# A change to a kernel

A Trainium2 kernel in raw Bass for eight cores. Each change is traced through the code before it is run; then its result is given, and at the end why.

## The inputs

From the reference program:

~~~python
D_MODEL = 1024
BATCH = 8
SEQ = 2048
DEPTH = 1
DEC_BATCH = 16
DEC_SEQ = 64
PAST_LEN = 1024
CHUNK = 64
N_HEADS = 16
HEAD_DIM = 64
ATTN_DIM = N_HEADS * HEAD_DIM
CONV_DIM = 1024
CONV_WIDTH = 3
D_FF = 2816
Q_BLOCK = 128
N_MOD = 9
EPS = 1e-6
OFF_Q = 0
OFF_K = OFF_Q + ATTN_DIM
OFF_V = OFF_K + ATTN_DIM
OFF_F = OFF_V + ATTN_DIM
OFF_B = OFF_F + N_HEADS
OFF_C = OFF_B + CONV_DIM
OFF_X = OFF_C + CONV_DIM
OFF_GA = OFF_X + CONV_DIM
OFF_GC = OFF_GA + ATTN_DIM
IN_COLS = OFF_GC + CONV_DIM
MIX_DIM = ATTN_DIM
kernel_name = "fox_shortconv_macaron_adaln_stream"
def setup_inputs(seed: int = 0) -> dict:
    key = jax.random.key(seed)
    ks = jax.random.split(key, 24)
    f32 = jnp.float32
    nrm = lambda k, s, sc: jax.random.normal(k, s, f32) * sc
    gain = lambda k, s: 1.0 + 0.05 * jax.random.normal(k, s, f32)
    return {
        "x_prompt": nrm(ks[0], (BATCH, SEQ, D_MODEL), 1.0),
        "x_sample": nrm(ks[1], (DEC_BATCH, DEC_SEQ, D_MODEL), 1.0),
        "cache_k": nrm(ks[2], (DEPTH, DEC_BATCH, N_HEADS, PAST_LEN, HEAD_DIM), 1.0),
        "cache_v": nrm(ks[3], (DEPTH, DEC_BATCH, N_HEADS, PAST_LEN, HEAD_DIM), 1.0),
        "cache_logf": jax.nn.log_sigmoid(2.5 + jax.random.normal(ks[4], (DEPTH, DEC_BATCH, N_HEADS, PAST_LEN), f32)),
        "state_conv": nrm(ks[5], (DEPTH, DEC_BATCH, CONV_WIDTH - 1, CONV_DIM), 1.0),
        "c_prompt": nrm(ks[6], (BATCH, D_MODEL), 1.0),
        "c_sample": nrm(ks[7], (DEC_BATCH, D_MODEL), 1.0),
        "w_ada": nrm(ks[8], (DEPTH, D_MODEL, N_MOD * D_MODEL), D_MODEL ** -0.5),
        "b_ada": nrm(ks[9], (DEPTH, N_MOD * D_MODEL), 0.02),
        "g_ffn1": gain(ks[10], (DEPTH, D_MODEL)),
        "w_ffn1_in": nrm(ks[11], (DEPTH, D_MODEL, 2 * D_FF), D_MODEL ** -0.5),
        "w_ffn1_out": nrm(ks[12], (DEPTH, D_FF, D_MODEL), D_FF ** -0.5),
        "g_mix": gain(ks[13], (DEPTH, D_MODEL)),
        "w_in": nrm(ks[14], (DEPTH, D_MODEL, IN_COLS), D_MODEL ** -0.5),
        "b_f": jax.random.uniform(ks[15], (DEPTH, N_HEADS), f32, 1.0, 4.0),
        "conv_w": nrm(ks[16], (DEPTH, CONV_WIDTH, CONV_DIM), CONV_WIDTH ** -0.5),
        "w_out": nrm(ks[17], (DEPTH, MIX_DIM, D_MODEL), MIX_DIM ** -0.5),
        "g_ffn2": gain(ks[18], (DEPTH, D_MODEL)),
        "w_ffn2_in": nrm(ks[19], (DEPTH, D_MODEL, 2 * D_FF), D_MODEL ** -0.5),
        "w_ffn2_out": nrm(ks[20], (DEPTH, D_FF, D_MODEL), D_FF ** -0.5),
        "g_final": gain(ks[21], (D_MODEL,)),
    }
~~~

## The kernel

This version passes the check below. Parts that the changes do not touch are left out, as marked.

~~~python
import struct
import numpy as np
import concourse.bass as bass
import concourse.mybir as mybir
from concourse.bass_utils import run_bass_kernel_spmd
from contextlib import ExitStack
F32 = mybir.dt.float32
BF16 = mybir.dt.bfloat16
AF = mybir.ActivationFunctionType
ALU = mybir.AluOpType
NCORES = 8
D = 1024
NT = 2176
# ... lines 14 to 31 left out
def bfpair(v):
    hi = struct.unpack("<I", struct.pack("<f", v))[0] >> 16
    return struct.unpack("<f", struct.pack("<I", hi << 16 | hi))[0]
# ... lines 35 to 45 left out
    def mark(self, key):
        self.count += self.step
        self.value[key] = self.count
        return self.h, self.step
    def at(self, key):
        return self.value[key]
class Lane:
# ... lines 53 to 56 left out
    def wait_ge(self, sig, key):
        if self.dry:
            return
        v = sig.at(key)
        if self.met.get(sig.name, 0) < v:
            self.met[sig.name] = v
            self.e.wait_ge(sig.h, v)
# ... lines 64 to 72 left out
class Ring:
    def __init__(self, add):
        self.add = add
# ... lines 76 to 82 left out
    def pump(self, upto=None):
        while self.at < (len(self.plan) if upto is None else upto):
            key, slot, n = self.plan[self.at]
            prev = self.owner.get(slot)
            if prev is not None and prev not in self.freed:
# ... lines 88 to 90 left out
            self.add("wload", key=key, slot=slot, n=n, after=self.freed.get(prev))
# ... lines 92 to 95 left out
def make_plan():
    plan = []
    def add(k, **kw):
        kw["k"] = k
        plan.append(kw)
# ... lines 101 to 127 left out
    for j_, s_ in ((18, 4), (19, 5), (20, 7), (21, 2)):
        ring.put(("w1i", j_), s_, 2048)
# ... lines 130 to 158 left out
    def n_sq(p, tb, k, on="act", sqf=None):
# ... lines 160 to 168 left out
    def n_stats(p, tb, on_vec=False, lo=0, hi=8):
        if lo == 0:
            nbank[tb] = stat_bank()
        bank = nbank[tb]
        add("stat", p=p, tb=tb, bank=bank, summed=tb in summed, on_vec=on_vec, lo=lo, hi=hi,
            free=list(emptied[bank]) if lo == 0 else [])
        if hi < 8:
            return
        if tb in summed:
# ... lines 178 to 197 left out
    def ffn_in(name, j, tb, banks=None):
# ... lines 199 to 208 left out
    def out_phase(ph, nk, norm=None, p=None, after_x=None, order=ALL, between=None):
        prev = None
        sums_at = (0, 1, 2) if ph == 0 else (ALL if order is MID else (0, 1, 2, 3))
        def stats_of(tb, mo):
            if norm is None:
                return None
            if ph == 1:
                return prev if prev is not None and mo == (1 if tb < 4 else 4) else None
# ... lines 217 to 225 left out
        for tb in order:
# ... lines 227 to 244 left out
            prev = tb
# ... lines 246 to 265 left out
    for tb in (2, 3, 4):
# ... lines 267 to 296 left out
    many = lambda what, lo, hi: [(what, k) for k in range(lo, hi)]
# ... lines 298 to 308 left out
    for tb in range(5):
# ... lines 310 to 333 left out
        for tb in range(5):
# ... lines 335 to 340 left out
    p_banks = [5, 6, 7, 0, 1, 2]
    rot = {"s": 0, "o": 0, "p": 0, "pt": 0, "stg": 0, "stx": 0, "ob": 0}
    def nxt_of(key, lst):
        v_ = lst[rot[key] % len(lst)]
        rot[key] += 1
# ... lines 346 to 363 left out
    def stage(c, tb, what):
        if c == 0 and tb in (2, 3):
            i = rot["stx"]
            rot["stx"] += 1
            i = ("x", i)
        else:
            i = ("g", rot["stg"] % 3)
            rot["stg"] += 1
        prev = stg_prev.get(i)
        stg_prev[i] = (what, c, tb)
        return i, prev
    def proj_units(w, c, g, half, tb, evict, mark=None, last=False):
        box = {}
        cost = 4 * TBS[tb][1] / 512.0
        def u1():
            box["b"] = nxt_of("p", p_banks)
            add("proj", w=w, c=c, g=g, half=half, tb=tb, part=0, bank=box["b"], free=list(emptied[box["b"]]))
        def u2():
            add("proj", w=w, c=c, g=g, half=half, tb=tb, part=1, bank=box["b"], free=[])
            if last:
                ring.done(("in", c, g), ("proj", w, c, tb))
# ... lines 385 to 389 left out
    def k_units(c, tb):
        def evict(b):
            sg, prev = stage(c, tb, "ks")
            add("k_out", c=c, tb=tb, bank=b, sg=sg, prev=prev)
            emptied[b] = [("act", ("ks", c, tb))]
        return proj_units("k", c, 0, 0, tb, evict)
    def v_units(c, tg, last=False):
        tiles = list(range(tg * 4, min(17, tg * 4 + 4)))
        box = {}
        def evict():
            b = box["b"]
            sg, prev = stage(c, tg, "vs")
            add("v_out", c=c, tb=tg, bank=b, sg=sg, prev=prev, nt=len(tiles))
            emptied[b] = [("act", ("vs", c, tg))]
        def fin():
            if last:
                ring.done(("in", c, 0), ("vp", c, tg))
            held.add(box["b"])
            later(1, lambda: (evict(), held.discard(box["b"])))
        def u1():
            box["b"] = nxt_of("p", p_banks)
# ... lines 411 to 420 left out
    def q_units(c, tb, on_act=False):
# ... lines 422 to 436 left out
    def conv_units(c):
        units = []
        for tb in range(5):
            def ev_c(b, tb=tb):
                add("cc_out", c=c, tb=tb, bank=b, prev=conv_prev[0])
# ... lines 442 to 449 left out
            def ev_g(b, tb=tb):
                add("cg_out", c=c, tb=tb, bank=b, first=(c, tb) not in attn_done,
                    prev=(c, tb - 1) if tb else (c - 1, 4))
# ... lines 453 to 462 left out
        for tb in range(5):
# ... lines 464 to 477 left out
    def ob_next():
        x_ = rot["ob"] % 2
        rot["ob"] += 1
        return x_
    def exp_of(n, st, **kw):
        t = st["pt"] = rot["pt"] % 4
        rot["pt"] += 1
        add("exp", n=n, pt=t, bank=st["b"], after=pt_after.get(t), **kw)
        emptied[st["b"]] = [("act", ("exp", n))]
    def prompt_steps(c, qb, hh, obx):
        nt_ = 4 * qb + 4
        steps = []
        box = {}
        for i in range(nt_):
            lo = max(i - 4 * qb, 0) * 128
            st = {}
            def S(i=i, lo=lo, st=st):
                n = st["n"] = new_step(c)
                st["b"] = nxt_of("s", S_BANKS)
                add("S", n=n, c=c, qb=qb, hh=hh, i=i, lo=lo, diag=i >= 4 * qb, bank=st["b"],
                    free=list(emptied[st["b"]]))
            def E(lo=lo, st=st):
                exp_of(st["n"], st, lo=lo, hi=512)
            def V(i=i, lo=lo, st=st):
# ... lines 502 to 504 left out
                add("V", n=st["n"], c=c, qb=qb, hh=hh, i=i, lo=lo, pt=st["pt"], bank=box["o"],
                    free=box["free"] if i == 0 else [])
                pt_after[st["pt"]] = ("V", st["n"])
                if i == nt_ - 1:
# ... lines 509 to 517 left out
            steps.append(((512 - lo) / 512.0 + 0.25, S, E, V))
        return steps
    def sample_steps(c, s, obx):
        steps = []
        box = {}
        for part in range(3):
            st = {}
            def S(part=part, st=st):
                n = st["n"] = new_step(c)
                st["b"] = nxt_of("s", S_BANKS)
                add("SS", n=n, c=c, s=s, part=part, bank=st["b"], free=list(emptied[st["b"]]))
                last_sample[c] = n
            def E(part=part, st=st):
                exp_of(st["n"], st, lo=0, hi=512 if part < 2 else 128)
            def V(part=part, st=st):
                if part == 0:
                    box["o"] = nxt_of("o", O_BANKS)
                    box["free"] = list(emptied[box["o"]])
                add("SV", n=st["n"], c=c, s=s, part=part, pt=st["pt"], bank=box["o"],
                    free=box["free"] if part == 0 else [])
                pt_after[st["pt"]] = ("V", st["n"])
                if part == 2:
# ... lines 540 to 546 left out
            steps.append((1.0 if part < 2 else 0.4, S, E, V))
        return steps
    def transpose_out(c, tb, x_, nt_):
        b = nxt_of("p", p_banks)
        add("tr", c=c, tb=tb, ob=x_, nt=nt_, bank=b, free=list(emptied[b]))
# ... lines 552 to 557 left out
        assert (c, tb) in ga_evicted, (c, tb)
# ... lines 559 to 581 left out
    def f_block(tb):
        bank = nxt_of("p", p_banks)
# ... lines 584 to 589 left out
        def sums_of():
            add("f_sum", tb=tb)
            if tb == 2:
                add("row_in", c=0, part=0)
            if tb == 4:
                add("row_in", c=0, part=1)
        later(1, logits)
        later(4, sums_of)
    def row_loads(c):
        add("row_in", c=c, part=None, after=last_step.get(c - 2))
# ... lines 600 to 602 left out
    add("const_rows", st=0)
    add("kc_rows")
    run_mods(k_units(0, 0), 0)
    cnt["stat"] = 0
    run_mods(v_units(0, 0), 0)
    n_stats(1, 3)
    modq.extend([lambda i=i: n_mod(1, 3, i) for i in range(8)])
    add("vc_rows")
    cache_loads(0)
    f_block(0)
    run_mods(k_units(0, 1), 2)
    f_block(1)
    run_mods(v_units(0, 1), 2)
    f_block(2)
    run_mods(k_units(0, 2), 8)
    run_mods(v_units(0, 2) + q_units(0, 0, True))
    f_block(3)
    run_mods(q_units(0, 1, True))
    f_block(4)
    run_mods(q_units(0, 2, True))
# ... lines 623 to 633 stand in the diff
        xb = {}
        for qb in range(4):
            obx = {}
            for hh in range(2):
                all_steps += [(c,) + s_ for s_ in prompt_steps(c, qb, hh, obx)]
            if qb == 0:
                for s in range(2):
                    all_steps += [(c,) + s_ for s_ in sample_steps(c, s, xb)]
                all_steps.append((c, 0.0, None, None, lambda c=c: (cache_loads(c + 1) if c < 7 else None)))
    side_list = {}
    for c in range(8):
        lst = []
        gaw = [] if c == 0 else ga_wrap(c, 0) + ga_wrap(c, 4)
        lst += gaw + ga_wrap(c, 1)
        if c < 7:
            kvq = kv_units(c + 1)
            for tb in range(5):
                kvq += q_units(c + 1, tb)
            cv = conv_units(c)
            lst += cv[:8] + ga_wrap(c, 2) + cv[8:16] + ga_wrap(c, 3) + cv[16:] + kvq
# ... lines 654 to 660 left out
    wsum = [sum(s_[1] for s_ in all_steps if s_[0] == c) for c in range(8)]
# ... lines 662 to 704 left out
    for tb in (2, 3, 4):
# ... lines 706 to 715 left out
    for tb in MID:
# ... lines 717 to 729 left out
        for tb in range(5 if j < 20 else 4):
# ... lines 731 to 738 left out
    n_stats(3, 4, lo=0, hi=6)
    n_stats(3, 4, lo=6, hi=8)
# ... lines 741 to 744 left out
def build_program():
    plan, slot_of, gates = make_plan()
    nc = bass.Bass("TRN2", target_bir_lowering=False)
    def din(name, shape):
        return nc.dram_tensor(name, list(shape), F32, kind="ExternalInput").ap()
    def dout(name, shape):
        return nc.dram_tensor(name, list(shape), F32, kind="ExternalOutput").ap()
# ... lines 752 to 770 left out
    kTo = dout("kT", [D, NT])
    vo = dout("vo", [D, NT])
    lfo = dout("lf", [16, NT])
    cvo = dout("cvT", [128, 48])
    xs = nc.dram_tensor("xs", [128, XTOT], F32, kind="Internal").ap()
    fd = nc.dram_tensor("fd", [3, 16, NT], BF16, kind="Internal").ap()
    fcd = nc.dram_tensor("fcd", [3, 16, 2, PAST], BF16, kind="Internal").ap()
    with ExitStack() as ctx:
        def sb(name, shape, dt):
            return ctx.enter_context(nc.sbuf_tensor(name, list(shape), dt))
        RX = sb("RX", [128, XTOT], F32)
        H = sb("H", [128, 8, NT], BF16)
        RG = sb("RG", [128, 11 * NT], BF16)
        gv = RG[:, :].rearrange("p (j t) -> p j t", j=11)
        WSALL = sb("wsall", [128, NSLOT * 2048], BF16)
        WS = [WSALL[:, i * 2048:(i + 1) * 2048] for i in range(NSLOT)]
        MOD = sb("MOD", [128, 216], F32)
        DER = sb("DER", [128, 120], F32)
        BADA = sb("BADA", [128, 216], F32)
        G3 = sb("G3", [128, 96], F32)
        ones_bf = sb("ones_bf", [128, 128], BF16)
        ident_bf = sb("ident_bf", [128, 128], BF16)
        maskneg = sb("maskneg", [128, 128], BF16)
        zer_bf = sb("zer_bf", [128, 128], BF16)
        mask2 = sb("mask2", [128, 256], BF16)
        SCR = sb("scr", [128, 4224], BF16)
# ... lines 797 to 802 stand in the diff
        SCT = sb("SCT", [128, 32], F32)
        CVO = sb("CVO", [128, 48], F32)
        BFt = sb("BFt", [16, 1], F32)
        FL = sb("FL", [16, 2], F32)
        REC = sb("REC", [128, 8], F32)
        PB = [ctx.enter_context(nc.psum_tensor("pb%d" % i, [128, 512], F32)) for i in range(8)]
        SQB = [SCR[:, i * 512:(i + 1) * 512] for i in range(8)]
        SQF = [SCR[:, i * 1024:(i + 1) * 1024].bitcast(F32) for i in range(4)]
        SQS = [TW[3 + i][:, 256:512].bitcast(BF16) for i in range(2)]
        SQS.append(sb("sqs2", [128, 512], BF16)[:, :])
        SAB = [TW[3 + i][:, 0:256].bitcast(BF16) for i in range(2)]
        LNT = TW[2]
        ONESF = TW[5]
        T_C, T_CY, T_GC, T_M, T_A = TW[0], TW[1], TW[2], TW[3], TW[4]
        def xt(k, tb):
            n = TBS[tb][1]
            o = XOFF[tb] + k * n
            return RX[:, o:o + n]
        def xblock(tb):
            return slice(XOFF[tb], XOFF[tb] + 8 * TBS[tb][1])
        def rxb(byte_off, nelem):
# ... lines 824 to 828 left out
        CH = 16384
        q_aug = [rxb(0, 2 * NT).rearrange("p (h t) -> p h t", h=2),
                 rxb(2 * CH, 2 * NT).rearrange("p (h t) -> p h t", h=2)]
        v_ext = [rxb(8704, 17 * 132).rearrange("p (i h d) -> p i h d", i=17, h=2),
                 rxb(2 * CH + 8704, 17 * 132).rearrange("p (i h d) -> p i h d", i=17, h=2)]
        k_aug = [rxb(CH, 2 * NT).rearrange("p (h t) -> p h t", h=2),
                 rxb(3 * CH, 2 * NT).rearrange("p (h t) -> p h t", h=2)]
        STG = {("g", i): rxf(CH + 8704 + 2048 * i, 512) for i in range(3)}
        STG.update({("x", i): rxf(3 * CH + 2048 * i, 512) for i in range(4)})
        OB = [rxb(2 * CH + 13312 + 1024 * i, 512).rearrange("p (j f) -> p j f", j=4) for i in range(2)]
        TA = rxf(3 * CH + 8704, NT)
# ... lines 840 to 844 left out
        FFA = RG[0:16, 8 * NT + 2048:8 * NT + 2048 + 4364].bitcast(F32)[:, 2:2 + NT]
        FLFA = rg16(2176, NT)
        FHA = RG[0:16, 6528:6528 + 3 * NT].rearrange("p (r t) -> p r t", r=3)
        mv = RG[:, 0:8 * NT].rearrange("p (k t) -> p k t", k=8)
        PT = [RG[:, 8 * NT + i * 512:8 * NT + (i + 1) * 512] for i in range(4)]
        U = RG[:, 8 * NT + 2048:8 * NT + 2048 + 4364].bitcast(F32)
# ... lines 851 to 905 left out
        pe_done = sem("pe_done")
        act_done = sem("act_done")
        dve_done = sem("dve_done")
        pool_done = sem("pool_done")
# ... lines 910 to 919 left out
        fd_out = [sem("fd0_out", 16), sem("fd_out", 16)]
        lf_out = sem("lf_out", 16)
        row_first = sem("row_first", 16)
        row_rest = sem("row_rest", 16)
        row_in = [sem("row%d_in" % i, 16) for i in range(2)]
# ... lines 925 to 927 left out
        stg_out = {i: sem("stg_%s%d_out" % i, 16) for i in STG}
        y_out = sem("y_out", 16)
        cv_out = sem("cv_out", 16)
        signals = [pe_done, act_done, dve_done, pool_done, c_in, const_in, wf_in, fcd_out, lf_out, row_first, row_rest,
                   kc_in, vst_in, y_out, cv_out, *slot_in, *ada_in, *x_in, *lfc_in, *x_spilled, *fd_out,
                   *row_in, *kcrow_in, *stg_out.values()]
        def tensor_program(pe):
# ... lines 935 to 942 left out
            for t in plan:
                k = t["k"]
                if k == "stat":
                    p, tb, b = t["p"], t["tb"], t["bank"]
                    n = TBS[tb][1]
                    pe.wait_ge(pool_done, "ones")
                    bank_free(t)
                    if t["summed"]:
                        pe.wait_ge(pool_done, ("add", p, tb, 7))
                        ins = mm(PB[b][:, 0:n], lhsT=ones_bf[:], rhs=SQS[SQS_OF[tb]][:, 0:n], start=True, stop=True)
                    else:
# ... lines 954 to 956 left out
                        else:
                            pe.wait_ge(act_done, ("sq", p, tb, t["hi"] - 1))
                        for i in range(t["lo"], t["hi"]):
                            ins = mm(PB[b][:, 0:n], lhsT=ones_bf[:], rhs=SQB[i][:, 0:n], start=i == 0, stop=i == 7)
                    if t["hi"] == 8:
# ... lines 962 to 1034 left out
                elif k == "proj":
# ... lines 1036 to 1041 left out
                    for i in range(4 * t["part"], 4 * t["part"] + 4):
                        ins = mm(PB[b][:, 0:n], lhsT=v[:, t["half"], i, :], rhs=H[:, i, t0:t0 + n],
                                 start=i == 0, stop=i == 7)
                    if t["part"]:
                        ins.then_inc(*pe_done.mark(("proj", t["w"], c, tb)))
                elif k == "vproj":
# ... lines 1048 to 1057 left out
                    if t["end"]:
                        ins.then_inc(*pe_done.mark(("vp", c, tg)))
# ... lines 1060 to 1069 left out
                elif k == "S":
                    c, qb, hh, i, lo, b = t["c"], t["qb"], t["hh"], t["i"], t["lo"], t["bank"]
# ... lines 1072 to 1074 left out
                    if c == 0:
                        pe.wait_ge(act_done, ("q", c, qb))
                        pe.wait_ge(row_first, "k")
                        if qb > 0:
                            pe.wait_ge(row_rest, "k")
                    else:
                        pe.wait_ge(dve_done, ("q", c, qb))
                        pe.wait_ge(row_in[st], ("k", c))
                    bank_free(t)
                    ins = mm(PB[b][:, lo:512], lhsT=k_aug[st][0:68, hh, i * 128:(i + 1) * 128],
                             rhs=q_aug[st][0:68, hh, q0 + lo:q0 + 512], start=True, stop=not t["diag"])
                    if t["diag"]:
                        ins = mm(PB[b][:, lo:lo + 128], lhsT=ident_bf[:], rhs=maskneg[:], start=False, stop=True)
                    ins.then_inc(*pe_done.mark(("S", t["n"])))
                elif k == "V":
                    c, qb, hh, i, lo, b = t["c"], t["qb"], t["hh"], t["i"], t["lo"], t["bank"]
# ... lines 1091 to 1094 left out
                    for j in range(lo // 128, 4):
# ... lines 1096 to 1099 left out
                elif k == "SS":
                    c, s, part, b = t["c"], t["s"], t["part"], t["bank"]
                    qa, ka = q_aug[c % 2], k_aug[c % 2]
                    qc = NPR + SQ * s
                    if c == 0:
                        pe.wait_ge(act_done, ("q", c, 4))
                        pe.wait_ge(row_rest, "k")
                    else:
                        pe.wait_ge(dve_done, ("q", c, 4))
                        pe.wait_ge(row_in[c % 2], ("k", c))
                    bank_free(t)
                    if part < 2:
                        pe.wait_ge(kc_in, c)
                        pe.wait_ge(kcrow_in[s], c)
                        for i in range(4):
                            for hh in range(2):
                                o = (i * 2 + hh) * 64
                                ins = mm(PB[b][:, o:o + 64],
                                         lhsT=kc_aug[0:68, s, hh, (part * 4 + i) * 128:(part * 4 + i + 1) * 128],
# ... lines 1119 to 1127 left out
                elif k == "SV":
                    c, s, part, b = t["c"], t["s"], t["part"], t["bank"]
                    bank_free(t)
                    if part < 2:
                        pe.wait_ge(dve_done, ("vc", c))
                        pe.wait_ge(act_done, ("exp", t["n"]))
                        for i in range(4):
                            ins = mm(PB[b][:, 0:132], lhsT=PT[t["pt"]][:, i * 128:(i + 1) * 128],
                                     rhs=vc_ext[:, s, part * 4 + i, :, :].rearrange("p h d -> p (h d)"),
                                     start=part == 0 and i == 0, stop=False)
# ... lines 1138 to 1151 left out
        def scalar_program(act):
            actv = act.e.activation
            for t in plan:
                k = t["k"]
                if k == "csb":
                    act.wait_ge(c_in, 0)
                    actv(out=CSB[:], in_=CF[:], func=AF.Silu).then_inc(*act_done.mark("csb"))
                elif k == "sq":
# ... lines 1160 to 1169 left out
                    if t["sqf"] is not None:
                        act.wait_ge(pool_done, t["sqf"])
                    actv(out=SQB[i][:, 0:n], in_=xt(i, tb), func=AF.Square).then_inc(*act_done.mark(("sq", p, tb, i)))
                elif k == "sum":
# ... lines 1174 to 1176 left out
                    if t["after"] is not None:
                        act.wait_ge(pool_done, t["after"])
                    actv(out=SQF[t["s"]][:, 0:n], in_=xt(i, tb), func=AF.Square).then_inc(
                        *act_done.mark(("sqf", p, tb, i)))
                elif k == "stat":
                    p, tb, b = t["p"], t["tb"], t["bank"]
                    n = TBS[tb][1]
                    if t["hi"] < 8:
                        continue
                    act.wait_ge(pe_done, ("stat", p, tb))
                    actv(out=LNT[:, 0:n], in_=PB[b][:, 0:n], func=AF.Ln, bias=EPS, scale=1.0 / D).then_inc(
                        *act_done.mark(("ln", p, tb)))
                    act.wait_ge(act_done, ("ln", p, tb))
                    actv(out=rstd_of(p, tb, b), in_=LNT[:, 0:n], func=AF.Exp, scale=-0.5).then_inc(
                        *act_done.mark(("rstd", p, tb)))
                elif k == "mod":
# ... lines 1193 to 1195 left out
                    for (lo, ln_, seq_) in segs(tb):
                        ins = actv(out=H[:, i, t0 + lo:t0 + lo + ln_], in_=TW[t["t"]][:, lo:lo + ln_], func=AF.Identity,
                                   bias=mod_ap(SH_OF[p], i, seq_), scale=1.0)
                    ins.then_inc(*act_done.mark(("mod", p, tb, i)))
                elif k == "final" and t["on_pool"]:
                    tb, i = t["tb"], t["i"]
                    act.wait_ge(dve_done, ("x", 4, tb, i))
                    actv(out=xt(i, tb), in_=xt(i, tb), func=AF.Copy, scale=g3v[:, 3, i, 0:1]).then_inc(
                        *act_done.mark(("gain", tb, i)))
                elif k == "first_out":
                    act.wait_ge(pe_done, ("first", 7))
                    for j in range(2):
                        actv(out=SAB[j][:, 0:512], in_=PB[j][:, 0:512], func=AF.Silu).then_inc(
                            *act_done.mark(("silu", j)))
                elif k == "ffn":
                    n = TBS[t["tb"]][1]
                    n_ = t["n"]
                    act.wait_ge(pe_done, ("ffa", n_))
                    act.wait_ge(dve_done, ("gate", n_ - 2))
                    actv(out=SAB[n_ % 2][:, 0:n], in_=PB[t["ba"]][:, 0:n], func=AF.Silu).then_inc(
                        *act_done.mark(("silu", n_)))
                elif k in ("k_out", "v_out"):
# ... lines 1218 to 1229 stand in the diff
                    if not t["on_act"]:
                        continue
                    c, tb, b = t["c"], t["tb"], t["bank"]
                    t0, n = TBS[tb]
                    act.wait_ge(pe_done, ("proj", "q", c, tb))
                    act.wait_ge(x_spilled[0], 0)
                    for hh in range(2):
                        ins = actv(out=q_aug[c % 2][0:64, hh, t0:t0 + n], in_=PB[b][hh * 64:(hh + 1) * 64, 0:n],
                                   func=AF.Copy, scale=0.125)
                    ins.then_inc(*act_done.mark(("q", c, tb)))
                elif k == "ga_out":
                    c, tb, b = t["c"], t["tb"], t["bank"]
                    t0, n = TBS[tb]
                    act.wait_ge(pe_done, ("proj", "ga", c, tb))
                    if c > 0:
                        act.wait_ge(dve_done, ("go", c - 1, tb))
                    else:
                        act.wait_ge(x_spilled[3], 0)
                        act.wait_ge(x_spilled[4], 0)
                    actv(out=TA[:, t0:t0 + n], in_=PB[b][:, 0:n], func=AF.Tanh, scale=0.5).then_inc(
                        *act_done.mark(("ga", c, tb)))
                elif k == "cc_out":
                    c, tb, b = t["c"], t["tb"], t["bank"]
                    n = TBS[tb][1]
                    act.wait_ge(pe_done, ("proj", "c", c, tb))
                    if t["prev"] is not None:
                        act.wait_ge(dve_done, ("cx", *t["prev"]))
                    actv(out=T_C[:, 0:n], in_=PB[b][:, 0:n], func=AF.Copy).then_inc(*act_done.mark(("cc", c, tb)))
                elif k == "cg_out":
                    c, tb, b = t["c"], t["tb"], t["bank"]
                    n = TBS[tb][1]
                    act.wait_ge(pe_done, ("proj", "g", c, tb))
                    if t["prev"][0] >= 0:
                        act.wait_ge(dve_done, ("cm", *t["prev"]))
                    actv(out=T_GC[:, 0:n], in_=PB[b][:, 0:n], func=AF.Tanh, scale=0.5).then_inc(
                        *act_done.mark(("cg", c, tb)))
                elif k == "f_log":
                    tb = t["tb"]
                    n = TBS[tb][1]
                    FT1, FT2 = FT1S[tb % 2], FT2S[tb % 2]
                    act.wait_ge(dve_done, ("f_log", tb))
                    if tb > 1:
                        act.wait_ge(dve_done, ("flf", tb - 2))
                    actv(out=FT2[:, 0:n], in_=FT1[:, 0:n], func=AF.Abs).then_inc(*act_done.mark(("f_abs", tb)))
                    act.wait_ge(act_done, ("f_abs", tb))
                    actv(out=FT2[:, 0:n], in_=FT2[:, 0:n], func=AF.Exp, scale=-1.0).then_inc(
                        *act_done.mark(("f_exp", tb)))
# ... lines 1277 to 1282 stand in the diff
                    if t["after"] is not None:
                        act.wait_ge(pe_done, t["after"])
                    actv(out=PT[t["pt"]][:, lo:hi], in_=PB[t["bank"]][:, lo:hi], func=AF.Exp).then_inc(
                        *act_done.mark(("exp", t["n"])))
        def vector_program(dve):
            v = dve.e
            def own(key):
                dve.wait_ge(dve_done, key)
            for t in plan:
                k = t["k"]
                if k == "sq":
                    p, tb, i = t["p"], t["tb"], t["i"]
                    if t["on"] != "dve":
                        continue
                    n = TBS[tb][1]
                    dve.wait_ge(x_in[tb], 0)
                    if t["after"] is not None:
                        dve.wait_ge(pe_done, t["after"])
                    v.tensor_tensor(out=SQB[i][:, 0:n], in0=xt(i, tb), in1=xt(i, tb), op=ALU.mult).then_inc(
                        *dve_done.mark(("sq", p, tb, i)))
                elif k == "ada_slice":
# ... lines 1304 to 1334 left out
                elif k == "mod":
# ... lines 1336 to 1345 left out
                    for (lo, ln_, seq_) in segs(tb):
                        ins = v.scalar_tensor_tensor(
                            out=TW[t["t"]][:, lo:lo + ln_], in0=x_[:, lo:lo + ln_], scalar=der_ap(A_OF[p], i, seq_),
                            in1=PB[b][:, lo:lo + ln_], op0=ALU.mult, op1=ALU.mult)
# ... lines 1350 to 1369 left out
                elif k == "csum":
# ... lines 1371 to 1375 left out
                    if s == 1:
                        dve.wait_ge(pool_done, ("csplit", 0, hf))
# ... lines 1378 to 1383 left out
                elif k == "resid":
# ... lines 1385 to 1393 left out
                            own(("x", 2, tb, mo))
                    else:
                        own(("x", ph - 1, tb, mo))
                    for (lo, ln_, seq_) in segs(tb):
                        ins = v.scalar_tensor_tensor(
                            out=x_[:, lo:lo + ln_], in0=PB[b][:, lo:lo + ln_],
                            scalar=mod_ap(5, mo, seq_) if ph == 2 else der_ap(3 if ph < 2 else 4, mo, seq_),
                            in1=x_[:, lo:lo + ln_], op0=ALU.mult, op1=ALU.add)
                    ins.then_inc(*dve_done.mark(("x", ph, tb, mo)))
                elif k == "final":
                    tb, i, b = t["tb"], t["i"], t["bank"]
                    n = TBS[tb][1]
                    x_ = xt(i, tb)
                    if t["on_pool"]:
                        continue
                    dve.wait_ge(act_done, ("rstd", 3, tb))
                    own(("x", 4, tb, i))
                    v.scalar_tensor_tensor(
                        out=x_, in0=x_, scalar=g3v[:, 3, i, 0:1], in1=rstd_of(3, tb, b), op0=ALU.mult,
                        op1=ALU.mult).then_inc(*dve_done.mark(("final", tb, i)))
# ... lines 1414 to 1420 stand in the diff
                        dve.wait_ge(stg_out[("x", 3)], ("vs", 0, 3))
                        for i in range(3):
# ... lines 1423 to 1438 stand in the diff
                        continue
                    c, tb, b = t["c"], t["tb"], t["bank"]
                    t0, n = TBS[tb]
                    dve.wait_ge(pe_done, ("proj", "q", c, tb))
                    if c == 1:
                        dve.wait_ge(pool_done, ("f_split", 4))
                    for hh in range(2):
                        ins = v.tensor_scalar(
                            out=q_aug[c % 2][0:64, hh, t0:t0 + n], in0=PB[b][hh * 64:(hh + 1) * 64, 0:n],
                            scalar1=0.125, scalar2=None, op0=ALU.mult)
                    ins.then_inc(*dve_done.mark(("q", c, tb)))
                elif k == "cx_out":
                    c, tb, b = t["c"], t["tb"], t["bank"]
                    t0, n = TBS[tb]
                    if tb == 0:
                        dve.wait_ge(const_in, "conv")
                        if c == 0:
                            dve.wait_ge(pool_done, ("f_split", 4))
                            dve.wait_ge(pool_done, "u_pad")
                        v.tensor_copy(out=U[:, 2050:2182].rearrange("p (s r) -> p s r", s=2)[:, :, 0:2],
                                      in_=sctv[:, c, :, :]).then_inc(*dve_done.mark(("pad", c)))
                    dve.wait_ge(act_done, ("cc", c, tb))
                    dve.wait_ge(pe_done, ("proj", "x", c, tb))
# ... lines 1462 to 1486 left out
                elif k == "cb_out":
                    c, tb, b = t["c"], t["tb"], t["bank"]
                    n = TBS[tb][1]
                    dve.wait_ge(pe_done, ("proj", "b", c, tb))
# ... lines 1491 to 1499 left out
                elif k == "cg_out":
# ... lines 1501 to 1504 left out
                    if c == 1:
                        dve.wait_ge(lf_out, 4)
                        dve.wait_ge(fd_out[0], 0)
                        dve.wait_ge(fd_out[1], 4)
# ... lines 1509 to 1520 left out
                elif k == "gate_out":
# ... lines 1522 to 1526 left out
                    if c == 1:
                        dve.wait_ge(lf_out, 4)
                        dve.wait_ge(fd_out[0], 0)
                        dve.wait_ge(fd_out[1], 4)
# ... lines 1531 to 1542 left out
                elif k == "fin":
# ... lines 1544 to 1549 left out
                    if hh == 0:
                        dve.wait_ge(x_spilled[2], 0)
                        dve.wait_ge(pool_done, ("f_split", 4))
# ... lines 1553 to 1604 left out
                elif k == "vc_out":
                    c = t["c"]
                    dve.wait_ge(vst_in, c)
                    dve.wait_ge(pool_done, "vc_rows")
# ... lines 1609 to 1611 left out
        def gpsimd_program(pool):
            g = pool.e
            last = [None]
            def own():
                if last[0] is not None:
                    pool.wait_ge(pool_done, last[0])
            def end(ins, key):
                ins.then_inc(*pool_done.mark(key))
# ... lines 1620 to 1630 left out
            for t in plan:
# ... lines 1632 to 1683 left out
                    pool.wait_ge(dve_done, ("csum", s, hf))
                    if (s, hf) != (0, 0):
                        pool.wait_ge(fcd_out, ((0, 0), (0, 1), (1, 0))[2 * s + hf - 1])
                    split(cF[hf], cR, cH, 512, ("csplit", s, hf))
                elif k == "final" and t["on_pool"]:
                    tb, i = t["tb"], t["i"]
                    x_ = xt(i, tb)
                    pool.wait_ge(act_done, ("rstd", 3, tb))
                    pool.wait_ge(act_done, ("gain", tb, i))
                    end(g.tensor_tensor(out=x_, in0=x_, in1=rstd_of(3, tb, t["bank"]), op=ALU.mult), ("final", tb, i))
                elif k == "const_rows":
                    st = t["st"]
                    if st == 0:
                        pool.wait_ge(x_spilled[0], 0)
                        pool.wait_ge(x_spilled[1], 0)
                        pool.wait_ge(act_done, ("mod", 1, 1, 7))
                    else:
                        for i in (2, 3):
                            pool.wait_ge(x_spilled[i], 0)
                        for i in range(4):
                            pool.wait_ge(stg_out[("x", i)], (("ks", 0, 2), ("vs", 0, 2), ("ks", 0, 3), ("vs", 0, 3))[i])
                        pool.wait_ge(act_done, ("mod", 1, 3, 7))
                        pool.wait_ge(dve_done, ("flf", 4))
                    own()
                    end(g.memset(q_aug[st][64:68, :, :].bitcast(F32), bfpair(1.0)), ("q_one", st))
                    own()
                    end(g.memset(k_aug[st][64:68, :, :].bitcast(F32), bfpair(-1.0)), ("k_one", st))
                    own()
                    end(g.memset(v_ext[st][:, :, :, 64:66].bitcast(F32), bfpair(2.0)), ("v_one", st))
                elif k == "kc_rows":
                    pool.wait_ge(pe_done, ("out", 1, 3, 7))
                    own()
                    end(g.memset(kc_aug[64:68, :, :, :].bitcast(F32), bfpair(-1.0)), "kc_one")
                    own()
                    end(g.memset(U[:, 0:2], 0.0), "u_pad")
                elif k == "vc_rows":
                    own()
                    pool.wait_ge(act_done, ("sqf", 1, 3, 7))
                    end(g.memset(vc_ext[:, :, :, :, 64:66].bitcast(F32), bfpair(2.0)), "vc_rows")
                elif k == "cache_in":
                    c = t["c"]
                    if t["after"] is not None:
                        pool.wait_ge(pe_done, ("V", t["after"]))
                        pool.wait_ge(dve_done, ("vc", c - 1))
                    own()
                    g.dma_start(out=kc_aug[0:64, :, :, :].rearrange("p s h t -> p (s h t)"),
                                in_=kcT[c * 64:(c + 1) * 64, :]).then_inc(*kc_in.mark(c))
                    g.dma_start(out=SCR[:, 0:2048], in_=vc[c * 128:(c + 1) * 128, :]).then_inc(*vst_in.mark(c))
                elif k == "f_sum":
                    tb = t["tb"]
                    t0, n = TBS[tb]
                    if tb == 0:
                        pool.wait_ge(x_spilled[2], 0)
                        pool.wait_ge(act_done, ("mod", 1, 2, 7))
                    pool.wait_ge(dve_done, ("ff", tb))
                    split(FFA[:, t0:t0 + n], FR, FHA[:, :, t0:t0 + n], n, ("f_split", tb))
# ... lines 1740 to 1756 stand in the diff
                k = t["k"]
                if k == "in_c":
                    s_.dma_start(out=CF[:], in_=cT).then_inc(*c_in.mark(0))
                elif k == "in_x":
                    tb = t["tb"]
                    if tb == 1:
                        sp.wait_ge(ada_in[3], 0)
                    elif tb == 2:
                        sp.wait_ge(slot_in[4], ("w1i", 4))
                    elif tb > 2:
                        sp.wait_ge(x_in[tb - 1], 0)
                    s_.dma_start(out=RX[:, xblock(tb)], in_=xT[:, xblock(tb)]).then_inc(*x_in[tb].mark(0))
                elif k == "in_const":
                    s_.dma_start(out=BADA[:], in_=b_ada3).then_inc(*const_in.mark("bada"))
                    s_.dma_start(out=G3[:], in_=g3).then_inc(*const_in.mark("g3"))
                    s_.dma_start(out=CW[:], in_=conv_wT).then_inc(*const_in.mark("cw"))
                    s_.dma_start(out=SCT[:], in_=scT).then_inc(*const_in.mark("sct"))
                    s_.dma_start(out=BFt[:], in_=b_f).then_inc(*const_in.mark("conv"))
                    const_in.value["ada"] = const_in.value["conv"]
                elif k == "lfc_in":
                    s, hf = t["s"], t["hf"]
                    if s == 1:
                        sp.wait_ge(dve_done, ("csum", 0, hf))
                    else:
                        sp.wait_ge(pe_done, ("ada_slice", 3))
                    s_.dma_start(out=cA[hf], in_=lfc[s, :, hf * 512:hf * 512 + 512]).then_inc(*lfc_in[hf].mark(s))
                elif k == "csum":
                    s, hf = t["s"], t["hf"]
                    sp.wait_ge(pool_done, ("csplit", s, hf))
                    s_.dma_start(out=fcd[:, :, s, hf * 512:hf * 512 + 512].rearrange("r h t -> h r t"),
                                 in_=cH).then_inc(*fcd_out.mark((s, hf)))
                elif k == "spill":
                    tb = t["tb"]
                    sp.wait_ge(dve_done, ("x", 1, tb, 7))
                    s_.dma_start(out=xs[:, xblock(tb)], in_=RX[:, xblock(tb)]).then_inc(*x_spilled[tb].mark(0))
                elif k in ("k_out", "v_out"):
                    c, tb = t["c"], t["tb"]
                    t0, n = TBS[tb]
                    key = ("ks" if k == "k_out" else "vs", c, tb)
                    sp.wait_ge(act_done, key)
                    d = kTo if k == "k_out" else vo
                    s_.dma_start(out=d[c * 128:(c + 1) * 128, t0:t0 + n],
                                 in_=STG[t["sg"]][:, 0:n]).then_inc(*stg_out[t["sg"]].mark(key))
                elif k == "f_sum":
                    tb = t["tb"]
                    t0, n = TBS[tb]
                    sp.wait_ge(dve_done, ("flf", tb))
                    s_.dma_start(out=lfo[:, t0:t0 + n], in_=FLFA[:, t0:t0 + n]).then_inc(*lf_out.mark(tb))
                elif k == "cache_in":
                    c = t["c"]
                    sp.wait_ge(fcd_out, (1, 1))
                    sp.wait_ge(pool_done, "kc_one")
                    if t["after"] is not None:
                        sp.wait_ge(pe_done, ("V", t["after"]))
# ... lines 1811 to 1817 stand in the diff
                    sp.wait_ge(fd_out[1], 4)
                    sp.wait_ge(pool_done, ("v_one", 1))
                    if t["after"] is not None:
                        sp.wait_ge(pe_done, ("V", t["after"]))
                    s_.dma_start(out=q_aug[st][64:65, :, :], in_=fd[0:1, 2 * c:2 * c + 2, :]).then_inc(
                        *row_in[st].mark(("q", c)))
                    s_.dma_start(out=k_aug[st][65:68, :, :], in_=fd[:, 2 * c:2 * c + 2, :]).then_inc(
                        *row_in[st].mark(("k", c)))
                elif k == "x_back":
                    tb = t["tb"]
                    sp.wait_ge(x_spilled[tb], 0)
                    sp.wait_ge(pe_done, ("V", t["after"]))
                    if tb == 1:
                        for i in range(3):
                            sp.wait_ge(stg_out[("g", i)], stg_last[("g", i)])
                    if tb == 2:
                        sp.wait_ge(pe_done, ("tr", 7, 3))
                    if tb >= 3:
                        sp.wait_ge(dve_done, ("go", 7, 3))
                    s_.dma_start(out=RX[:, xblock(tb)], in_=xs[:, xblock(tb)]).then_inc(*x_in[tb].mark("back"))
                elif k == "conv_state":
                    sp.wait_ge(dve_done, ("cv", 7))
                    s_.dma_start(out=cvo, in_=CVO[:, :]).then_inc(*cv_out.mark(0))
                elif k == "final" and t["i"] % 4 == 3:
                    tb, i = t["tb"], t["i"]
                    n = TBS[tb][1]
                    o = XOFF[tb] + (i - 3) * n
                    if tb == 3:
                        sp.wait_ge(dve_done, ("final", tb, i - 1))
                        sp.wait_ge(pool_done, ("final", tb, i))
                    else:
                        sp.wait_ge(dve_done, ("final", tb, i))
                    s_.dma_start(out=yT[:, o:o + 4 * n], in_=RX[:, o:o + 4 * n]).then_inc(*y_out.mark((tb, i)))
            sp.wait_ge(y_out, (4, 7))
            sp.wait_ge(cv_out, 0)
            sp.wait_ge(lf_out, 4)
            for i, key in stg_last.items():
                sp.wait_ge(stg_out[i], key)
        stg_last = {}
        for t in plan:
            if t["k"] in ("k_out", "v_out"):
                stg_last[t["sg"]] = ("ks" if t["k"] == "k_out" else "vs", t["c"], t["tb"])
        for program in (tensor_program, scalar_program, vector_program, gpsimd_program, sync_program):
            program(Lane(Stub(), True))
        for sig in signals:
            sig.count = 0
# ... lines 1864 to 1881 left out
def _prep(x_prompt, x_sample, cache_k, cache_v, cache_logf, state_conv, c_prompt, c_sample,
# ... lines 1883 to 1916 left out
    for c in range(NCORES):
        s0, s1 = 2 * c, 2 * c + 1
        xt = np.concatenate([x_prompt[c], x_sample[s0], x_sample[s1]], axis=0)
        x3 = xt.T.reshape(8, 128, NT)
# ... lines 1921 to 1932 left out
def _assemble(R):
# ... lines 1934 to 1943 left out
    for c in range(NCORES):
# ... lines 1945 to 1948 left out
        kk = np.asarray(r["kT"]).reshape(16, 64, NT).transpose(0, 2, 1)
        vv = np.asarray(r["vo"]).reshape(8, 128, 17, 2, 64).transpose(0, 3, 2, 1, 4).reshape(16, NT, 64)
# ... lines 1951 to 1973 left out
~~~

## The check

Each version is built for the chip and then run in the instruction-level simulator with its race detector on. The run must end, and the outputs must be finite and agree with the reference within bounds. A version can fail by a data race, a semaphore race, a deadlock, NaN or inf, wrong values, a read of memory that it has not written, or a refusal by the build. The simulator fills memory that was never written with NaN and refuses most reads of bytes that still belong to an earlier tile.

## Change 1, to the kernel above

~~~diff
--- before.py
+++ after.py
@@ -623,11 +623,13 @@
     run_mods(k_units(0, 3) + v_units(0, 3) + k_units(0, 4) + v_units(0, 4, last=True))
     for tb in (3, 4):
         run_mods(q_units(0, tb, True))
+    add("exp_table")
     add("const_rows", st=1)
+    del p_banks[3:]
+    rot["p"] = 0
     for tb in (0, 4):
         run_units(ga_wrap(0, tb))
     flush()
-    del p_banks[3:]
     LA = 2
     all_steps = []
     for c in range(8):
@@ -797,6 +799,7 @@
         TW = [sb("tw%d" % i, [128, 512], F32) for i in range(6)]
         WF = sb("WF", [128, 128], BF16)
         CF = sb("CF", [128, 24], F32)
+        ONE1 = sb("ONE1", [128, 1], F32)
         CSB = sb("CSB", [128, 24], BF16)
         CW = sb("CW", [128, 24], F32)
         CWH = sb("CWH", [128, 24], F32)
@@ -1218,12 +1221,13 @@
                     c, tb, b = t["c"], t["tb"], t["bank"]
                     n = TBS[tb][1]
                     if k == "k_out":
-                        act.wait_ge(dve_done, ("k", c, tb))
-                    else:
-                        act.wait_ge(dve_done, ("v", c, tb))
+                        act.wait_ge(pe_done, ("proj", "k", c, tb))
+                    else:
+                        act.wait_ge(pe_done, ("vp", c, tb))
                     act.wait_ge(x_spilled[1 if t["sg"][0] == "g" else 3], 0)
                     if t["prev"] is not None:
                         act.wait_ge(stg_out[t["sg"]], t["prev"])
+                        act.wait_ge(dve_done, ("k" if t["prev"][0] == "ks" else "v", *t["prev"][1:]))
                     actv(out=STG[t["sg"]][:, 0:n], in_=PB[b][:, 0:n], func=AF.Copy).then_inc(
                         *act_done.mark(("ks" if k == "k_out" else "vs", c, tb)))
                 elif k == "q_out":
@@ -1277,6 +1281,8 @@
                     act.wait_ge(act_done, ("f_exp", tb))
                     actv(out=FT2[:, 0:n], in_=FT2[:, 0:n], func=AF.Ln, bias=1.0, scale=1.0).then_inc(
                         *act_done.mark(("f_ln", tb)))
+                elif k == "exp_table":
+                    actv(out=ONE1[:], in_=CF[:, 0:1], func=AF.Exp).then_inc(*act_done.mark("exp_table"))
                 elif k == "exp":
                     lo, hi = t["lo"], t["hi"]
                     act.wait_ge(pe_done, ("S", t["n"]))
@@ -1414,7 +1420,7 @@
                 elif k == "k_out":
                     c, tb, b = t["c"], t["tb"], t["bank"]
                     t0, n = TBS[tb]
-                    dve.wait_ge(pe_done, ("proj", "k", c, tb))
+                    dve.wait_ge(act_done, ("ks", c, tb))
                     if c < 2:
                         dve.wait_ge(x_spilled[1 + 2 * c], 0)
                     if c == 1:
@@ -1423,16 +1429,16 @@
                             dve.wait_ge(stg_out[("x", i)], (("ks", 0, 2), ("vs", 0, 2), ("ks", 0, 3))[i])
                     for hh in range(2):
                         ins = v.tensor_copy(out=k_aug[c % 2][0:64, hh, t0:t0 + n],
-                                            in_=PB[b][hh * 64:(hh + 1) * 64, 0:n])
+                                            in_=STG[t["sg"]][hh * 64:(hh + 1) * 64, 0:n])
                     ins.then_inc(*dve_done.mark(("k", c, tb)))
                 elif k == "v_out":
                     c, tb, b, nt_ = t["c"], t["tb"], t["bank"], t["nt"]
-                    dve.wait_ge(pe_done, ("vp", c, tb))
+                    dve.wait_ge(act_done, ("vs", c, tb))
                     if c < 2:
                         dve.wait_ge(x_spilled[2 * c], 0)
                     v.tensor_copy(
                         out=v_ext[c % 2][:, tb * 4:tb * 4 + nt_, :, 0:64],
-                        in_=PB[b][:, 0:nt_ * 128].rearrange("p (i h d) -> p i h d", i=nt_, h=2)).then_inc(
+                        in_=STG[t["sg"]][:, 0:nt_ * 128].rearrange("p (i h d) -> p i h d", i=nt_, h=2)).then_inc(
                         *dve_done.mark(("v", c, tb)))
                 elif k == "q_out":
                     if t["on_act"]:
@@ -1740,17 +1746,6 @@
                     own()
                     g.dma_start(out=fd[:, :, t0:t0 + n].rearrange("r h t -> h r t"),
                                 in_=FHA[:, :, t0:t0 + n]).then_inc(*fd_out[tb > 0].mark(tb))
-                elif k == "row_in" and t["c"] == 0:
-                    lo, hi = (0, 512) if t["part"] == 0 else (512, NT)
-                    own()
-                    if t["part"] == 0:
-                        pool.wait_ge(fd_out[0], 0)
-                        sig = row_first
-                    else:
-                        pool.wait_ge(fd_out[1], 4)
-                        sig = row_rest
-                    g.dma_start(out=q_aug[0][64:65, :, lo:hi], in_=fd[0:1, 0:2, lo:hi]).then_inc(*sig.mark("q"))
-                    g.dma_start(out=k_aug[0][65:68, :, lo:hi], in_=fd[:, 0:2, lo:hi]).then_inc(*sig.mark("k"))
         def sync_program(sp):
             s_ = sp.e
             for t in plan:
@@ -1811,7 +1806,18 @@
                     for s in range(2):
                         s_.dma_start(out=kc_aug[65:68, s, :, :], in_=fcd[:, 2 * c:2 * c + 2, s, :]).then_inc(
                             *kcrow_in[s].mark(c))
-                elif k == "row_in" and t["c"] > 0:
+                elif k == "row_in" and t["c"] == 0:
+                    part = t["part"]
+                    lo, hi = (0, 512) if part == 0 else (512, NT)
+                    sig = row_first if part == 0 else row_rest
+                    sp.wait_ge(pool_done, ("v_one", 0))
+                    if part == 0:
+                        sp.wait_ge(fd_out[0], 0)
+                    else:
+                        sp.wait_ge(fd_out[1], 4)
+                    s_.dma_start(out=q_aug[0][64:65, :, lo:hi], in_=fd[0:1, 0:2, lo:hi]).then_inc(*sig.mark("q"))
+                    s_.dma_start(out=k_aug[0][65:68, :, lo:hi], in_=fd[:, 0:2, lo:hi]).then_inc(*sig.mark("k"))
+                elif k == "row_in":
                     c = t["c"]
                     st = c % 2
                     sp.wait_ge(fd_out[0], 0)
~~~

### Trace

1. The hunks in order.
 - Plan: `add("exp_table")` is added before `const_rows` st=1, and `del p_banks[3:]` moves ahead of `ga_wrap(0, 0)` and `ga_wrap(0, 4)` with `rot["p"] = 0`.
 - `ONE1` is a new SBUF tensor [128,1] F32.
 - Scalar `k_out`/`v_out` waits on `pe_done` instead of `dve_done`, and adds a `dve_done` wait for the slot's previous user.
 - Scalar `exp_table` writes `ONE1` from `CF[:, 0:1]`.
 - Vector `k_out`/`v_out` waits on `act_done` and reads `STG[t["sg"]]` instead of `PB[b]`.
 - The Pool `row_in` block for c=0 is removed; SP gets a `row_in` branch for c=0 with a `v_one` wait. It touches `q_aug[0]`, `k_aug[0]`, `row_first`, `row_rest`.

2. `exp_table`: are the bytes of `CF` written? `in_c` loads all of `CF`, and ScalarE already ran `act.wait_ge(c_in, 0)` at `csb`. Exp of a normal draw is finite. The output has its own 4 bytes per partition and no visible reader. Input and output are fp32 in SBUF, legal for ScalarE. Closed by the `c_in` wait.

3. Bank rotation: can the reset hand out a bank that is still held? Counting "p" takes from `k_units(0, 0)`: k00 0, v00 1, f0 2, k01 3, f1 4, v01 5, f2 6, k02 7, v02 8, q00 9, f3 10, q01 11, f4 12, q02 13, k03 14, v03 15, k04 16, v04 17, q03 18, q04 19. So q03 sits in index 0 (bank 5) and q04 in index 1 (bank 6). After the reset, ga(0,0) takes bank 5, last used by q03, a whole pair of units earlier; ga(0,4) takes bank 6 after q04's eviction is due. The `free=list(emptied[...])` list carries the waits. The hold rule inside `nxt_of` is left out; the printed counts show no clash.

4. PSUM side of `k_out`: `emptied[b] = [("act", ("ks", c, tb))]`. Formerly ScalarE came after VectorE, so this covered both readers. Now ScalarE is the only reader of the bank, after `("proj", "k", c, tb)`, so the mark still covers everything. For `v_out` it is the same with `("vp", c, tb)`. Closed; the two-reader bank conflict also cannot arise.

5. Staging reuse among stagers: slot ("g", i) is rewritten by ScalarE three uses later. It waits for `stg_out[sg]` at `prev` and for `dve_done` at `("k" or "v", *prev[1:])`. With prev=("ks",0,0) that is ("k",0,0), the mark on the VectorE copy that reads the slot. Cyclic waiting? VectorE waits for `("ks", c, tb)`, which waits only for earlier plan entries. No cycle.

6. Values: `k_aug[...][0:64, hh]` reads `STG[hh*64:(hh+1)*64, 0:n]`, fp32 copies of the same PSUM values, rounded to bf16 once. `v_out` reads `0:nt_*128`; for tb=4, nt_=1 and n=128, so 128 written columns. Closed.

7. SP `row_in` for c=0: `v_one` st=0 is marked last of the three memsets, each after `own()`, so `q_one` and `k_one` are complete. `fd_out[0]` and `fd_out[1]` at 4 are waited. `row_first` "k" is 32, which needs both DMAs whole. In the plan the entries follow f_sum 2 and f_sum 4, whose producers do not need later SP work. No deadlock appears.

8. The removed Pool block took with it Pool's waits on `fd_out[0]` and `fd_out[1]`. Readers of `FHA` before its overwrite keep their own waits: VectorE at c=1 waits `lf_out`, `fd_out[0]`, `fd_out[1]`. Nothing found lost for that buffer.

9. Other writers over the staging bytes: STG is now also read by VectorE, so every other overwriter must wait for VectorE. `STG ("x", i)` is `rxf(3 * CH + 2048 * i, 512)`, bytes 3·CH+0 to 3·CH+8192. `k_aug[1]` is `rxb(3 * CH, 2 * NT)`, bytes 3·CH+0 to 3·CH+8704. They are the same bytes. The x slots in order are 0: ks(0,2), 1: vs(0,2), 2: ks(0,3), 3: vs(0,3).
 - Writer one, VectorE `k_out` c=1, comes after the reads: it waits for `act_done` ("ks", 1, tb), and before that mark ScalarE has waited in `cc_out` for a `dve_done` "cx" mark later than the reads. Closed.
 - Writer two, Pool `const_rows` st=1: `g.memset(k_aug[st][64:68, :, :].bitcast(F32), bfpair(-1.0))`, partitions 64 to 67 over all 8704 bytes. VectorE reads x3 on all 128 partitions in `v_out(0,3)`, and x2 on partitions 64 to 127 for hh=1 in `k_out(0,3)`. The bytes overlap.

10. What orders that memset after those reads? Pool waits `x_spilled[2]`, `x_spilled[3]`, `stg_out[("x", i)]` for the four keys, `act_done` ("mod",1,3,7), `dve_done` ("flf",4), and itself. `stg_out` x3 means the output DMA has read the slot; that DMA waits only `act_done` ("vs",0,3), as the VectorE copy does. DMA and copy are siblings, so one finishing says nothing of the other.

11. Does ("flf",4) stand after `v_out(0,3)` on VectorE? `f_block(4)` queues `later(4, sums_of)`, called before q(0,2). The following units are q02 u1, u2, k03 u1, u2, then v03's. So f_sum 4 falls due around the end of k03, while `v_out(0,3)` is issued only after v03's units plus `later(1)`. The body marking `flf` and the body of `later` are left out, but a four-unit delay places flf 4 ahead of `v_out(0,3)`, and about level with `k_out(0,3)`. The `flf` wait therefore does not cover x3.

12. Any other chain? ScalarE's new `dve_done` wait on prev applies only to reused slots; each x slot is used once, with `prev` None. SP does not wait for ("v",0,3) before the x3 DMA. Pool's own earlier work in the printed lines waits `ff` 4, of the same `f_sum` entry. The old code needed nothing here, because VectorE read PSUM and only the DMA read STG.

13. Forecast: steps 2 to 8 close. The Pool memset of `k_aug[1]` rows 64 to 67 and VectorE's read of STG x3 (probably x2 too) touch the same SBUF bytes with no printed wait between them. A race detector should report this first. If the memset did win in time, wrong V values would follow, but the missing order is met earlier. The remaining doubt is the left-out placing of `flf`.

Verdict before the run: it fails with a data race (chance of passing: 14 in 100).

### Result

The version failed with a data race.

~~~text
RaceCondition: Single-core race (core 0)
WRITE(RX) without proper synchronization with prior op READ(RX) which is DVE instruction #365, but this WRITE is only synchronized with DVE instructions through #362.
Prior Instruction I-15880 : DVE TensorCopy out=[dt.bfloat16@RX_set+5936:[[34816, 128], [66, 8], [1, 64]]] in=[dt.float32@RX_set+13824:[[17408, 128], [1, 512]]]  update:S[dve_done]++1
Current Instruction I-21768 :  PL Memset out=[dt.float32@RX_set+1126400:[[17408, 4], [1, 2176]]] mode=Const constant=3212885888  update:S[pool_done]++1
~~~

## Trying a fix

Steps 9 to 12 found this fault. READ #365 starts at 13824*4 = 3*CH+6144, slot ("x", 3), and writes `v_ext[0]` group 3: `v_out(0,3)`. The WRITE is the `k_one` memset at 3*CH, ordered only through #362. Printed `x_back` tb=1 likewise waits only for `stg_out` of the g slots.

~~~diff
--- before.py
+++ after.py
@@ -1711,4 +1711,6 @@
                         pool.wait_ge(act_done, ("mod", 1, 3, 7))
                         pool.wait_ge(dve_done, ("flf", 4))
+                        pool.wait_ge(dve_done, ("k", 0, 3))
+                        pool.wait_ge(dve_done, ("v", 0, 3))
                     own()
                     end(g.memset(q_aug[st][64:68, :, :].bitcast(F32), bfpair(1.0)), ("q_one", st))
@@ -1837,4 +1839,5 @@
                         for i in range(3):
                             sp.wait_ge(stg_out[("g", i)], stg_last[("g", i)])
+                            sp.wait_ge(dve_done, ("k" if stg_last[("g", i)][0] == "ks" else "v", *stg_last[("g", i)][1:]))
                     if tb == 2:
                         sp.wait_ge(pe_done, ("tr", 7, 3))
~~~

The Pool waits put both copies out of x2 and x3 before the memset, and the earlier copies precede them on VectorE. The SP waits do the same for the last g readers before the block returns. Each awaited copy stands earlier in the plan and depends on earlier work, so no cycle should arise. The remaining risk is an order lost in left-out lines, such as one formerly carried by Pool's `row_in` waits, hidden behind this first report. Chance of passing: 80 in 100.

The patched version passed the check.

The run confirms the Pool repair: the memset now follows the VectorE reads, so it cures the fault. The patched version was not run on a chip. With one in-order mark count, ("k", 0, 3) adds nothing to ("v", 0, 3). It is false that `x_back` waits "only" for `stg_out`: `sp.wait_ge(pe_done, ("V", t["after"]))` stands there too. Its value is left out, so that hunk's need is unproven. The memsets lose some freedom to start early.

## Why change 1 failed

The rule is on the page "Trainium Architecture — The Big Picture" of the Trainium skill: engines run independently, and unsynchronised access to the same memory is a hazard. The output DMA and VectorE's copy both follow the same ScalarE mark, so neither proves the other done. Before the change only the DMA read this slot, so Pool's `stg_out` wait was enough.

On a chip, a memset landing early would put constants into V; not run.

The trace in hindsight. The forecast was right, by the real cause: steps 9 to 11 decided it. Step 9 followed only the x slots: it left out `x_back` for tb=1, which later overwrites the g slots that VectorE now reads too. The printed lines do not show whether its wait for ("V", t["after"]) already covered those reads. Step 11 rested on left-out bodies of `later` and the `flf` mark; the message settles that the old Pool waits fell short of `v_out(0,3)`. The x2 suspicion stays open, since the message names x3 alone, but the patched version waits for ("k", 0, 3) as well and orders that read too. Step 3 leaned on the unseen rest of `nxt_of`.

To carry over. When a copy is moved to read a staging buffer instead of PSUM, list every later writer of the staging bytes, including aliases under another name, and check that each is ordered after the new reader, by a wait or an explicit drain or through a chain of waits, and not merely after the DMA that reads the same slot.
